# A change to a kernel

A Trainium2 kernel in Tile. Each change is traced through the code before it is run; then its result is given, and at the end why.

## The inputs

From the reference program:

~~~python
D_MODEL = 2048
BATCH = 1
SEQ = 256
DEPTH = 2
CTX_LEN = 256
GRID_W = 64
CHUNK = 128
EPS = 1e-6
A_HEADS = 4
A_DIM = 128
A_WIDTH = A_HEADS * A_DIM
B_HEADS = 8
B_KV_HEADS = 2
HEAD_DIM = 128
B_GROUP = B_HEADS // B_KV_HEADS
B_WIDTH = B_HEADS * HEAD_DIM
B_KV_WIDTH = B_KV_HEADS * HEAD_DIM
WINDOW = 128
ROPE_THETA = 10000.0
ROPE_FREQS = HEAD_DIM // 4
C_GROUPS = 4
C_DIM = 128
C_WIDTH = C_GROUPS * C_DIM
MIX_WIDTH = A_WIDTH + B_WIDTH + C_WIDTH
SPLIT_SIZES = (A_WIDTH, A_WIDTH, A_WIDTH, B_WIDTH, B_KV_WIDTH, B_KV_WIDTH, B_WIDTH, C_WIDTH, C_WIDTH)
IN_COLS = 3 * A_WIDTH + 2 * B_WIDTH + 2 * B_KV_WIDTH + 2 * C_WIDTH
NEG_INF = -1e30
kernel_name = "hybrid_gmlp_swa_fnet_diffusion_trunk"
_drawn_inputs = setup_inputs
def setup_inputs(seed: int = 0) -> dict:
    key = jax.random.key(seed)
    ks = jax.random.split(key, 20)
    nrm = jax.random.normal
    f32 = jnp.float32
    return {
        "x": nrm(ks[0], (BATCH, SEQ, D_MODEL), f32),
        "c": nrm(ks[1], (BATCH, D_MODEL), f32),
        "ctx": nrm(ks[2], (BATCH, CTX_LEN, D_MODEL), f32),
        "c_ctx": nrm(ks[3], (D_MODEL,), f32),
        "w_mod": nrm(ks[4], (DEPTH, D_MODEL, 3 * D_MODEL), f32) * D_MODEL ** -0.5,
        "b_mod": nrm(ks[5], (DEPTH, 3 * D_MODEL), f32) * 0.01,
        "g_pre": 1.0 + 0.01 * nrm(ks[6], (DEPTH, D_MODEL), f32),
        "g_post": 1.0 + 0.01 * nrm(ks[7], (DEPTH, D_MODEL), f32),
        "w_in": nrm(ks[8], (DEPTH, D_MODEL, IN_COLS), f32) * D_MODEL ** -0.5,
        "w_out": nrm(ks[9], (DEPTH, MIX_WIDTH, D_MODEL), f32) * MIX_WIDTH ** -0.5,
        "g_sgu": 1.0 + 0.01 * nrm(ks[10], (DEPTH, A_WIDTH), f32),
        "w_sgu": nrm(ks[11], (DEPTH, A_HEADS, CHUNK, CHUNK), f32) * CHUNK ** -0.5,
        "b_sgu": nrm(ks[12], (DEPTH, A_HEADS, CHUNK), f32) * 0.01,
        "sink": nrm(ks[13], (DEPTH, B_HEADS), f32) * 0.5,
        "w_fourier": nrm(ks[14], (DEPTH, C_GROUPS, C_DIM, C_DIM), f32) * C_DIM ** -0.5,
        "b_fourier": nrm(ks[15], (DEPTH, C_GROUPS, C_DIM), f32) * 0.01,
    }
def setup_inputs(seed=0):
    import zlib
    import numpy as np
    out = dict(_drawn_inputs(seed))
    spreads = {}
    factors = {'b_mod': 3.051,
     'g_pre': 5.301,
     'g_post': 7.411,
     'g_sgu': 8.0,
     'b_sgu': 8.0,
     'sink': 8.0,
     'b_fourier': 8.0}
    for name, (base, spread) in spreads.items():
        noise = np.random.default_rng([zlib.crc32(name.encode()), seed]).standard_normal(out[name].shape)
        drawn = base * np.exp(spread * noise) if base else spread * noise
        out[name] = __import__('jax').numpy.asarray(drawn.astype(out[name].dtype))
    for name, factor in factors.items():
        out[name] = (out[name] * factor).astype(out[name].dtype)
    return out
~~~

## The kernel

This version passes the check below. Parts that the changes do not touch are left out, as marked.

~~~python
from contextlib import ExitStack
import concourse.bass as bass
import concourse.tile as tile
from concourse import mybir
from concourse._compat import with_exitstack
F32 = mybir.dt.float32
F32R = mybir.dt.float32r
BF16 = mybir.dt.bfloat16
AF = mybir.ActivationFunctionType
ALU = mybir.AluOpType
P = 128
D = 2048
KT = D // P
S = 256
T = 2 * S
EPS = 1e-6
SCALE = 128 ** -0.5
NEG = -1e30
ORDER = [0, 1, 2, 3, 12, 13, 14, 15, 4, 5, 6, 7, 8, 9, 10, 11]
PAIRS, ALONE = [0, 2, 4, 6], list(range(8, KT))
COL = dict(au=0, av=512, ag=1024, q=1536, k=2560, v=2816, bg=3072, cx=4096, cg=4608)
def units():
    u = []
    u += [("av", COL["av"], 512, 4 * i, 4) for i in range(4)]
    u += [("au01", COL["au"], 256, 8 * i, 8) for i in range(2)]
    u += [(f"au{h}", COL["au"] + 128 * h, 128, 0, 16) for h in (2, 3)]
    u += [(f"cx{h}", COL["cx"] + 128 * h, 128, 0, 16) for h in range(4)]
    u += [(f"ag{h}", COL["ag"] + 128 * h, 128, 0, 16) for h in range(4)]
    u += [(f"cg{h}", COL["cg"] + 128 * h, 128, 0, 16) for h in range(4)]
    u += [(f"k{h}", COL["k"] + 128 * h, 128, 0, 16) for h in range(2)]
    u += [("v", COL["v"], 256, 8 * i, 8) for i in range(2)]
    u += [(f"q{h}", COL["q"] + 128 * h, 128, 0, 16) for h in range(8)]
    u += [(f"bg{h}", COL["bg"] + 128 * h, 128, 0, 16) for h in range(8)]
    return u
UNITS = units()
UIDX = {}
for _i, _u in enumerate(UNITS):
    UIDX.setdefault(_u[0], []).append(_i)
CONST = [("ident", 128), ("sel", 2), ("selq", 32), ("cos", 256), ("sin", 256), ("cc", 128), ("sc", 128),
         ("m0", 128), ("ct", 256), ("nst", 256)]
COFF, _o = {}, 0
for _n, _w in CONST:
    COFF[_n] = (_o, _w)
    _o += _w
NCONST = _o
NFIRST = 162
NKEEP = COFF["m0"][0]
VEC = [("bmod", 48), ("gpre", 16), ("gpost", 16), ("gsgu", 4), ("bf", 4)]
# ... lines 49 to 52 left out
NVEC = _o
@with_exitstack
def trunk_kernel(ctx: ExitStack, tc: tile.TileContext, xT, xhalf, cT, wss, wsl, wmod, win, wout0, wout1, const, vec, rows,
                 wmat, bs, sink, out):
    nc = tc.nc
    V, A, G, PE, DMA = nc.vector, nc.scalar, nc.gpsimd, nc.tensor, nc.sync
    pool = ctx.enter_context(tc.tile_pool(name="sb", bufs=1))
    psum = ctx.enter_context(tc.tile_pool(name="ps", bufs=1, space=bass.MemoryType.PSUM))
    W2K = 7
    cnt = [0]
    def sb(shape, dt, tag, bufs=1):
        cnt[0] += 1
        return pool.tile(shape, dt, tag=tag, bufs=bufs, name=f"{tag}_{cnt[0]}")
    def w2k(shape, dt=F32):
        return sb(shape, dt, "w2k", W2K)
    def mm_ps(name="mm"):
        cnt[0] += 1
        return psum.tile([P, 512], F32, tag="mm", bufs=6, name=f"ps_{name}_{cnt[0]}")
    def ms_ps(name="ms"):
        cnt[0] += 1
        return psum.tile([P, 512], F32, tag="ms", bufs=2, name=f"ps_{name}_{cnt[0]}")
    ct = sb([P, KT, 2], F32, "ct")
    DMA.dma_start(ct, cT)
    vecs = sb([P, 2, NVEC], F32, "vecs")
    DMA.dma_start(vecs, vec)
    cst = sb([P, NKEEP - P], F32, "cst")
    ones = sb([P, P], F32, "ones")
    V.memset(ones, 1.0)
    mhalf = sb([P, 4], F32, "mhalf")
    V.memset(mhalf, -0.5)
    zero4 = sb([P, 4], F32, "zero4")
    V.memset(zero4, 0.0)
    cs = sb([P, KT, 2], F32, "cs")
    A.activation(cs, ct, AF.Silu)
    cpad = sb([P, KT, 32], F32, "kt0")
    V.memset(cpad, 0.0)
    V.tensor_copy(cpad[:, :, 0:2], cs)
    class low:
        def __init__(self, n):
            self.n = n
        def __enter__(self):
            self.p = tc.cur_priority
            tc.cur_priority = self.p + self.n
        def __exit__(self, *a):
            tc.cur_priority = self.p
    def cc(name):
        o, w = COFF[name]
        return cst[:, o - P:o - P + w]
    def vc(l, name):
        o, w = VOFF[name]
        return vecs[:, l, o:o + w]
    identr = sb([P, P], F32R, "identr")
    ident = identr.bitcast(F32)
    gs = [sb([P, KT, 2], F32, f"gs{l}") for l in range(2)]
    sh = [sb([P, KT, 2], F32, f"sh{l}") for l in range(2)]
    gg0 = sb([P, KT, 2], F32, "gg0")
    g1 = []
    def mod_cols(l, cb, ps8):
        what, j0 = cb // 4, (cb % 4) * 4
        b = vc(l, "bmod")[:, cb * 4:cb * 4 + 4].unsqueeze(2).to_broadcast([P, 4, 2])
        sl = slice(j0, j0 + 4)
        if what == 0:
            V.tensor_tensor(out=sh[l][:, sl], in0=ps8, in1=b, op=ALU.add)
        else:
            dst = (gs[l] if what == 1 else gg0)[:, sl]
            g = vc(l, "gpre" if what == 1 else "gpost")[:, sl].unsqueeze(2).to_broadcast([P, 4, 2])
            V.scalar_tensor_tensor(out=dst, in0=ps8, scalar=1.0 if what == 1 else 0.0, in1=b,
                                   op0=ALU.add, op1=ALU.add)
            V.tensor_tensor(out=dst, in0=dst, in1=g, op=ALU.mult)
    def mod_start(k0, nk):
        ps = ms_ps("mod")
        n = 2 * P * nk
        for kg in range(4):
            src = wss[PAIRS.index(k0), kg] if nk == 2 else wsl[ALONE.index(k0), kg]
            if nk == 1:
                tags = (("mraw", "mraw", "macc", "vv"), ("mg", "mgl", "yo0 yo1", "yo2 yo3"))[k0 % 2][kg]
            else:
                tags = " ".join(f"{t}{8 + 2 * kg + i}" for i in range(2) for t in ("hh", "hl"))
            tags = tags.split()
            ws, step = [], 4 // len(tags)
            for kk, tag in zip(range(0, 4, step), tags):
                w = sb([P, step, n], F32, tag, 2 if tag == "mraw" else 1)
                DMA.dma_start(w, src[:, kk:kk + step])
                ws += [w[:, i] for i in range(step)]
            for kk in range(4):
                PE.matmul(ps[32 * kk:32 * kk + 32, 0:n], cpad[:, kg * 4 + kk], ws[kk], start=kg == 0,
                          stop=kg == 3, tile_position=(0, 32 * kk))
            if kg < 3:
                yield
        r = w2k([P, n])
        V.transpose(r, ps[:, 0:n])
        yield
        ps = ms_ps("modc")
        rv = r.rearrange("p (j q c) -> p j q c", q=4, c=32)
        for q in range(4):
            PE.matmul(ps[32 * q:32 * q + 32, 0:4 * nk], cc("selq"), rv[:, :, q, 0:2], start=True, stop=True,
                      tile_position=(0, 32 * q))
        v = ps[:, 0:4 * nk].rearrange("p (j s) -> p j s", s=2)
        sl = slice(k0, k0 + nk)
        bm = vc(0, "bmod")
        def wide(c):
            return c.unsqueeze(2).to_broadcast([P, nk, 2])
        V.scalar_tensor_tensor(out=gs[0][:, sl], in0=v[:, 0:nk], scalar=1.0, in1=wide(bm[:, 16 + k0:16 + k0 + nk]),
                               op0=ALU.add, op1=ALU.add)
        V.tensor_tensor(out=gs[0][:, sl], in0=gs[0][:, sl], in1=wide(vc(0, "gpre")[:, sl]), op=ALU.mult)
        V.tensor_tensor(out=sh[0][:, sl], in0=v[:, nk:2 * nk], in1=wide(bm[:, sl]), op=ALU.add)
    def mod_dve(l, cb, red):
        acc = sb([P, 2, 512], F32, "macc")
        for kg in range(4):
            for kk in range(4):
                if kk % 2 == 0:
                    w = sb([P, 2, 512], F32, "mraw", 2)
                    DMA.dma_start(w, wmod[(cb - 8) if l == 0 else 4 + cb, kg][:, kk:kk + 2])
                for s in range(2):
                    c = cs[:, kg * 4 + kk, s:s + 1]
                    if kg == 0 and kk == 0:
                        V.tensor_scalar(out=acc[:, s], in0=w[:, kk % 2], scalar1=c, scalar2=None, op0=ALU.mult)
                    else:
                        V.scalar_tensor_tensor(out=acc[:, s], in0=w[:, kk % 2], scalar=c, in1=acc[:, s],
                                               op0=ALU.mult, op1=ALU.add)
                if kk % 2 and (kg < 3 or kk < 3):
                    yield
        t = sb([P, 2, 512], F32, "mraw", 2)
# ... lines 176 to 180 left out
    def mod_four(l, cbs):
        red = sb([P, 4, 2, 16], F32, "red", 2)
        for i, cb in enumerate(cbs):
            yield from mod_dve(l, cb, red[:, i])
        later.add(mod_end(l, cbs, red), 45.0)
    def mod_end(l, cbs, red):
        ps = ms_ps("modc")
        for q in range(4):
            PE.matmul(ps[32 * q:32 * q + 32, 0:32], cc("selq"),
                      red.rearrange("p c s (j q) -> p c s j q", q=4)[:, :, :, :, q], start=True, stop=True,
                      tile_position=(0, 32 * q))
        for i, cb in enumerate(cbs):
            mod_cols(l, cb, ps[:, 8 * i:8 * i + 8].rearrange("p (s j) -> p j s", s=2))
        yield 0.0
    def mod_gate1():
        for c, tag in enumerate(("ctrh", "ctrl", "nstrh", "nstrl")):
            acc = sb([P, 512], F32, tag)
            for kk in range(KT):
                if kk % 2 == 0:
                    w = sb([P, 2, 512], F32, "mraw", 2)
                    DMA.dma_start(w, wmod[12 + c, kk // 4][:, kk % 4:kk % 4 + 2])
                if kk == 0:
                    V.tensor_scalar(out=acc, in0=w[:, 0], scalar1=cs[:, 0, 0:1], scalar2=None, op0=ALU.mult)
                else:
                    V.scalar_tensor_tensor(out=acc, in0=w[:, kk % 2], scalar=cs[:, kk, 0:1], in1=acc,
                                           op0=ALU.mult, op1=ALU.add)
                if kk % 2 and kk < KT - 1:
                    yield
            g1.append(acc)
            yield
    def gate1():
        for c in range(4):
            r = sb([P, 2, 512], F32, "mraw", 2)
            DMA.dma_start(r, rows[None, :, c * 512:(c + 1) * 512].to_broadcast([P, 2, 512]))
            ps = ms_ps("gate")
            PE.matmul(ps, ones, g1[c], start=True, stop=True)
            V.tensor_tensor(out=g1[c], in0=r[:, 0], in1=ps, op=ALU.add)
            V.tensor_tensor(out=g1[c], in0=g1[c], in1=r[:, 1], op=ALU.mult)
            yield YT
    def mod_rest():
        yield from mod_four(0, range(8, 12))
        yield from mod_four(1, range(4, 8))
        yield from mod_four(1, range(0, 4))
        while "acc" not in state:
            yield
        yield from mod_gate1()
    state = {"ctx": [], "phase": "", "owed": 0.0}
    mods = mod_rest()
    LAG = 400
    YF = [5.0, 2.8], [3.8, 3.4]
    RATE = dict(au0=2, cx0=2.2, ag0=2.2, cg0=2.2, k0=2, v0=2, q0=1.8, bg0=2.2, out0=2.8,
                k1=2.5, v1=2.5, q1=1, bg1=2.2)
    NEAR = [1] * 6 + [0] * 6 + [1, 2, 3]
    LOWC = 60
    YT = 2.0
    YH = 2.0
    NX = [4, 2]
    YX, YR = [1.0, 2.0], 0.8
    YQ, YA, YB = [5.5, 6.0], [10.0, 8.0], [3.8, 4.0]
    def pace():
        state["owed"] += RATE.get(state["phase"], 0.0) / 2
        while state["owed"] >= 1:
            state["owed"] -= 1
            with low(LAG), tc.issue_after(W.last.ins):
                next(mods, None)
    class Later:
        def __init__(self):
            self.now, self.tasks = 0.0, []
        def add(self, gen, delay=0.0):
            self.tasks.append([self.now + delay, gen])
        def step(self, t):
            d = next(t[1], None)
            if d is None:
                self.tasks.remove(t)
            else:
                t[0] = max(t[0], self.now) + d
        def tick(self, dt):
            self.now += dt
            for t in list(self.tasks):
                if t[0] <= self.now:
                    self.step(t)
        def flush(self):
            while self.tasks:
                self.step(min(self.tasks, key=lambda t: t[0]))
    later = Later()
    HELD = 3
    NHI, NLO, NRAW = 4, 4, 3
    TAIL = [(("mraw", 2), ("mraw", 2)), (("macc", 1), ("ws bsb", 1)),
            (("yo8 yo9", 1), ("yo10 yo11", 1)), (("yo12 yo13", 1), ("yo14 yo15", 1))]
    BACK = 8
    class Stream:
        AHEAD = 3
        def __init__(self):
            self.src, self.out, self.pos, self.stop = [], [], 0, 0
            self.place, self.behind = {}, {}
            for l in range(2):
                def half(name, i, h):
                    return win[l, UIDX[name][i], h]
                for i in range(2):
                    self.src += [half("av", 2 * i, 0), half("au01", i, 0), half("av", 2 * i, 1),
                                 half("av", 2 * i + 1, 0), half("au01", i, 1), half("av", 2 * i + 1, 1)]
                for i, u in enumerate(UNITS):
                    if u[0] not in ("av", "au01"):
                        self.src += [win[l, i, 0], win[l, i, 1]]
                if l == 0:
                    self.src += [wout0[j, i] for j in range(KT) for i in range(2)]
                else:
                    self.src += [wout1[c, i] for c in range(4) for i in range(8)]
                if l == 0:
                    n = len(self.src) - 2 * HELD
                    self.place[n] = (("mraw", 2), ("mraw", 2))
                    self.place[n + 1] = (("macc", 1), ("mg", 1))
            for i, tags in enumerate(TAIL):
                self.place[len(self.src) - len(TAIL) + i] = tags
        def emit(self):
            tags = self.place.get(len(self.out), (("whi", NHI), ("wlo", NLO)))
            r = sb([P, 1024], F32, "raw", NRAW)
            DMA.dma_start(r, self.src[len(self.out)])
            hi, lo = ([sb([P, 1024 // len(t[0].split())], F32R, tag, t[1]) for tag in t[0].split()] for t in tags)
            with ExitStack() as after:
                for i in self.behind.get(len(self.out), ()):
                    after.enter_context(tc.issue_after(i.ins))
                n = 1024 // max(len(hi), len(lo))
                for i in range(0, 1024, n):
                    c = slice(i, i + n)
                    ph, pl = part((hi, lo), c)
                    A.copy(ph, r[:, c])
                    self.last = V.tensor_tensor(out=pl, in0=r[:, c], in1=ph.bitcast(F32), op=ALU.subtract)
            self.out.append((hi, lo))
        def fetch(self):
            while len(self.out) < min(self.pos + 1 + (NEAR[self.pos] if self.pos < len(NEAR) else self.AHEAD), self.stop or len(self.src)):
                self.emit()
        def next(self):
            self.fetch()
            pace()
            self.pos += 1
            return self.out[self.pos - 1]
    W = Stream()
    def mm3(ps, st, mv, start, stop):
        PE.matmul(ps, st[0], mv[0], start=start, stop=False)
        PE.matmul(ps, st[0], mv[1], start=False, stop=False)
        PE.matmul(ps, st[1], mv[0], start=False, stop=stop)
    def part(w, c):
        def of(t):
            if not isinstance(t, list):
                return t[:, c]
            n = t[0].shape[-1]
            return t[c.start // n][:, c.start % n:c.start % n + c.stop - c.start]
        return of(w[0]), of(w[1])
    split = {}
    def split_into(hi, lo, src):
        A.copy(hi, src)
        V.tensor_tensor(out=lo, in0=src, in1=hi.bitcast(F32), op=ALU.subtract)
        return hi, lo
    def split_of(src, tag):
        n = src.shape[-1]
        return split_into(sb([P, n], F32R, tag + "h"), sb([P, n], F32R, tag + "l"), src)
    def rstd_cols(sums, n, dim):
        t = sb([P, 4], F32, "rs_a", 2)
        V.tensor_scalar(out=t[:, :n], in0=sums, scalar1=1.0 / dim, scalar2=EPS, op0=ALU.mult, op1=ALU.add)
        r = sb([P, 4], F32, "rs_b", 2)
        G.tensor_tensor(out=r[:, :n], in0=t[:, :n], in1=mhalf[:, :n], op=ALU.pow)
        return r
    def rstd_diag(sums, n, dim):
        r = rstd_cols(sums, n, dim)
        dg = w2k([P, n, P])
        for j in range(n):
            V.tensor_scalar(out=dg[:, j], in0=ident, scalar1=r[:, j:j + 1], scalar2=None, op0=ALU.mult)
        return dg
    def col_sums(ps, q, n, start=True, stop=True):
        if start:
            PE.matmul(ps[:, 0:n], ones, zero4[:, 0:n], start=True, stop=False)
        for j in range(n):
            PE.matmul(ps[:, j:j + 1], q[:, j * P:(j + 1) * P], ones[:, 0:1], start=False, stop=stop and j == n - 1)
    def bcast(dg, n):
        ps = ms_ps("rb")
        PE.matmul(ps[:, 0:n * P], ones, dg.rearrange("p a b -> p (a b)"), start=True, stop=True)
        return ps
    yo = [None] * KT
    hh = [None] * KT
    hl = [None] * KT
    def new_h(k):
        hh[k] = sb([P, T], F32R, f"hh{k}")
        hl[k] = sb([P, T], F32R, f"hl{k}")
    def make_h(l, k, rb, streams):
        t = w2k([P, T])
        for s in streams:
            sl = slice(s * S, (s + 1) * S)
            rsl = slice((s - streams[0]) * S, (s - streams[0] + 1) * S)
            V.scalar_tensor_tensor(out=t[:, sl], in0=yo[k][:, sl], scalar=gs[l][:, k, s:s + 1],
                                   in1=rb[:, rsl], op0=ALU.mult, op1=ALU.mult)
        for s in streams:
            sl = slice(s * S, (s + 1) * S)
            first = A.activation(hh[k][:, sl], t[:, sl], AF.Identity, bias=sh[l][:, k, s:s + 1])
        for s in streams:
            sl = slice(s * S, (s + 1) * S)
            last = V.scalar_tensor_tensor(out=hl[k][:, sl], in0=t[:, sl], scalar=sh[l][:, k, s:s + 1],
                                          in1=hh[k][:, sl].bitcast(F32), op0=ALU.add, op1=ALU.subtract)
        return first, last
    def add_sq(acc, src, sl, first):
        if first:
            A.activation(acc[:, sl], src, AF.Square)
        else:
            q = w2k([P, T])
            A.activation(q[:, sl], src, AF.Square)
            V.tensor_tensor(out=acc[:, sl], in0=acc[:, sl], in1=q[:, sl], op=ALU.add)
    FULL, LAT, CTX = slice(0, T), slice(0, S), slice(S, T)
    PASS = 0.648 / T
    def tunit(n, sl=None):
        sl = slice(0, n) if sl is None else sl
        ps = mm_ps("t")
        for k in range(KT):
            if k % 8 == 0:
                w = W.next()
            c = slice((k % 8) * P, (k % 8 + 1) * P)
            mm3(ps[:, sl], part(w, c), (hh[k][:, sl], hl[k][:, sl]), k == 0, k == KT - 1)
            later.tick(PASS * n)
        return ps
    def hold_unit(ws, sl):
        ps = mm_ps("t")
        for k in range(KT):
            c = slice((k % 8) * P, (k % 8 + 1) * P)
            mm3(ps[:, sl], part(ws[k // 8], c), (hh[k][:, sl], hl[k][:, sl]), k == 0, k == KT - 1)
            later.tick(PASS * (sl.stop - sl.start))
        return ps
    blocks = [(k, 2) for k in PAIRS] + [(k, 1) for k in ALONE]
    def layer(l):
        last = l == 1
        n = S if last else T
        nt = n // P
        ysl = (lambda k: yo[k][:, S:T]) if last else (lambda k: yo[k])
        y1 = {}
        if last:
            a = sb([P, 4, 256], F32, "vv")
            c = [sb([P, 2, S], F32, f"kt{j}") for j in range(2)]
            for j in range(4):
                y1[j], y1[12 + j] = a[:, j], c[j // 2][:, j % 2]
        ytmp = (lambda k: y1.get(k)) if last else ysl
        av = [mm_ps("av") for _ in range(nt)]
        au = [mm_ps("au") for _ in range(2)]
        def start_av(k, ts):
            c = slice((k % 2) * 512, (k % 2 + 1) * 512)
            for t in ts:
                sl = slice(t * P, (t + 1) * P)
                mm3(av[t], (hh[k][:, sl], hl[k][:, sl]), part(avw, c), k == 0, k == KT - 1)
        def start_au(k):
            for j in range(2):
                c = slice((k % 4) * 256 + j * P, (k % 4) * 256 + (j + 1) * P)
                mm3(au[j][:, 0:n], part(auw, c), (hh[k][:, 0:n], hl[k][:, 0:n]), k == 0, k == KT - 1)
            later.tick(PASS * 512 * nt + PASS * n * 2)
        for i, (k0, nk) in enumerate(blocks):
            mod = mod_start(*blocks[i + 1]) if l == 0 and i + 1 < len(blocks) else iter(())
            def step():
                next(mod, None)
            for k in range(k0, k0 + nk):
                made = prep_h(l, k)
            if l == 1 and i == 0:
                W.behind = {len(W.out): made, len(W.out) + 1: made}
                with tc.issue_after(made[0].ins), tc.issue_after(made[1].ins):
                    state["late"]()
            if k0 % 2 == 0:
                avw = W.next()
            if k0 % 4 == 0:
                auw = W.next()
            for _ in range(2 if nk == 2 else 4):
                step()
            start_av(k0, range(nt))
            if nk == 2:
                start_au(k0)
                step()
                step()
                start_av(k0 + 1, range(nt // 2))
            step()
            if nk == 2:
                start_av(k0 + 1, range(nt // 2, nt))
            start_au(k0 + nk - 1)
        if l == 0:
            for k in range(KT):
                yo[k] = sb([P, T], F32, f"yo{k}")
            DMA.dma_start(cst[:, NFIRST - P:], const[:, NFIRST:NKEEP])
            with low(LOWC):
                for name in ("m0", "ct", "nst"):
                    o, w = COFF[name]
                    raw = w2k([P, w])
                    DMA.dma_start(raw, const[:, o:o + w])
                    if w == P:
                        split[name] = sb([P, P], F32R, f"{name}r")
                        A.copy(split[name], raw)
                    else:
                        split[name] = split_of(raw, f"{name}r")
        ws = sb([P, 4, P], F32, "ws")
        DMA.dma_start(ws, wmat[l, 0])
        wf = w2k([P, 4, P])
        DMA.dma_start(wf, wmat[l, 1])
        bsb = sb([P, 4, P], F32, "bsb")
        DMA.dma_start(bsb, bs[l][None].to_broadcast([P, 4, P]))
        skb = sb([P, 8], F32, "skb")
        DMA.dma_start(skb, sink[l][None].to_broadcast([P, 8]))
        nskb = sb([P, 8], F32, "nskb")
        V.tensor_scalar(out=nskb, in0=skb, scalar1=-1.0, scalar2=None, op0=ALU.mult)
        def branch_a():
            vt = [w2k([P, 512]) for _ in range(nt)]
            ss = sb([P, 4], F32, "ss")
            for j in range(2):
                A.activation(ytmp(j), au[j][:, 0:n], AF.Gelu_apprx_tanh)
            for t in range(nt):
                A.activation(vt[t], av[t], AF.Gelu_apprx_tanh)
            for t in range(nt):
                A.activation(av[t], vt[t], AF.Square, accum_out=ss[:, t:t + 1])
            r = rstd_cols(ss[:, 0:nt], nt, 512)
            for t in range(nt):
                V.tensor_scalar(out=vt[t], in0=vt[t], scalar1=r[:, t:t + 1], scalar2=None, op0=ALU.mult)
            yield 12.0 if l == 0 else 7.0
            for h in range(4):
                ps = ms_ps("mix")
                for t in range(nt):
                    PE.matmul(ps[:, t * P:(t + 1) * P], vt[t][:, h * P:(h + 1) * P], ws[:, h], start=True, stop=True)
                m = w2k([P, nt, P])
                V.scalar_tensor_tensor(out=m, in0=ps[:, 0:n].rearrange("p (t q) -> p t q", q=P),
                                       scalar=vc(l, "gsgu")[:, h:h + 1],
                                       in1=bsb[:, h].unsqueeze(1).to_broadcast([P, nt, P]),
                                       op0=ALU.mult, op1=ALU.add)
                V.tensor_tensor(out=ytmp(h), in0=ytmp(h), in1=m.rearrange("p t q -> p (t q)"), op=ALU.mult)
                yield (12.0 if h == 1 else 2.0) if l == 0 else (7.0 if h == 1 else 2.0)
        mg = sb([P, 4, 2, P], F32R, "mg"), sb([P, 4, 2, P], F32R, "mgl")
        def fourier_mats():
            for j, nm in enumerate(("cc", "sc")):
                ps = ms_ps("mg")
                PE.matmul(ps, cc(nm), wf.rearrange("p g d -> p (g d)"), start=True, stop=True)
                split_into(mg[0][:, :, j], mg[1][:, :, j], ps.rearrange("p (g d) -> p g d", d=P))
            yield 0.0
        def fourier(g, ps):
            e = w2k([P, n // S, 2, P])
            p2 = ps[:, 0:n].rearrange("p (s t) -> p s t", t=S)
            A.copy(e[:, :, :, 0:1], ps[:, 0:n].rearrange("p (s j t) -> p s j t", j=2, t=P)[:, :, :, 0:1])
            back = w2k([P, n // S, P])
            A.copy(back, p2[:, :, P:S])
            for j, op in enumerate((ALU.add, ALU.subtract)):
                V.tensor_tensor(out=e[:, :, j, 1:P], in0=p2[:, :, 1:P], in1=back[:, :, P - 1:0:-1], op=op)
            x = split_into(w2k([P, n], F32R), w2k([P, n], F32R), e.rearrange("p s j t -> p (s j t)"))
            yield YF[l][0]
            z = mm_ps("z")
            mgg = [m[:, g].rearrange("p a b -> p (a b)") for m in mg]
            for s in range(n // S):
                a = ms_ps("f1")
                for j in range(2):
                    t = 2 * s + j
                    mm3(a[:, j * 256:(j + 1) * 256], part(x, slice(t * P, (t + 1) * P)), mgg, True, True)
                a1 = w2k([P, 2, P], F32R), w2k([P, 2, P], F32R)
                split_into(*a1, a.rearrange("p (q d) -> p q d", d=P)[:, 0::3])
                split_into(a1[0][0:1, 1], a1[1][0:1, 1], a[0:1, 256:384])
                yield YF[l][1]
                zs = z[:, s * S:(s + 1) * S]
                for j, nm in enumerate(("ct", "nst")):
                    mm3(zs, [m[:, j] for m in a1], split[nm], j == 0, j == 1)
            A.activation(ytmp(12 + g), z[:, 0:n], AF.Identity, bias=vc(l, "bf")[:, g:g + 1])
        def rope(hi, lo, ps):
            nrot[0] += 1
            rot = rots[nrot[0] % 4]
            for a in range(4):
                b = a ^ 1
                A.copy(rot[32 * a:32 * a + 32], ps[32 * b:32 * b + 32, 0:S])
            t = w2k([P, S])
            V.tensor_tensor(out=t, in0=ps[:, 0:S], in1=cc("cos"), op=ALU.mult)
# ... lines 545 to 549 left out
        kt, vv = [], None
        rots, nrot = [], [0]
        def attention(h, ps):
# ... lines 553 to 588 left out
            for i, (s, w) in enumerate(sc):
                for b in range(T // w):
                    c = i + b
                    A.activation(prob[i][:, b * w:(b + 1) * w], prob[i][:, b * w:(b + 1) * w], AF.Copy,
                                 scale=den[:, c:c + 1])
            yield YA[l]
            o, pts = None, []
            def pv(half):
                for j in range(2):
                    kk = 2 * half + j
                    dst, kv = (o[:, LAT], kk) if half < 2 else (o[:, CTX], 2 + j)
                    mm3(dst, part(vv, slice(kv * 256 + g * P, kv * 256 + (g + 1) * P)),
                        part(pts[half], slice(j * S, (j + 1) * S)), kk in (0, 4), kk in (3, 5))
            halves = 2 if last else 3
            for half in range(halves):
                tp = ms_ps("tp")
                for j in range(2):
                    for b in range(2):
                        kk = 2 * half + j
                        src = prob[b][:, kk * P:(kk + 1) * P] if half < 2 else \
                            prob[2][:, b * S + j * P:b * S + (j + 1) * P]
                        PE.transpose(tp[:, (2 * j + b) * P:(2 * j + b + 1) * P], src, ident)
                pts.append(split_into(w2k([P, 512], F32R), w2k([P, 512], F32R), tp))
                if half == 0:
                    o = mm_ps("o")
                else:
                    pv(half - 1)
                yield YB[l]
            pv(halves - 1)
            A.copy(ysl(4 + h), o[:, 0:n])
        def gate(k, ps):
            assert not last or k in state["ctx"]
            th = w2k([P, n])
            A.activation(th, ps[:, 0:n], AF.Tanh, scale=0.5)
            V.scalar_tensor_tensor(out=th, in0=th, scalar=1.0, in1=ps[:, 0:n], op0=ALU.add, op1=ALU.mult)
            V.scalar_tensor_tensor(out=ysl(k), in0=th, scalar=0.5, in1=ysl(k) if 4 <= k < 12 else ytmp(k), op0=ALU.mult, op1=ALU.mult)
        later.add(branch_a())
        later.add(fourier_mats(), 3.0)
        later.tick(0.0)
        state["phase"] = f"au{l}"
        for h in (2, 3):
            ps = tunit(n)
            A.activation(ytmp(h), ps[:, 0:n], AF.Gelu_apprx_tanh)
        after_start(l)
        state["phase"] = f"cx{l}"
        for g in range(4):
            ps = tunit(n)
            later.add(fourier(g, ps))
            later.tick(0.0)
        state["phase"] = f"ag{l}"
        for h in range(4):
            ps = tunit(n)
            gate(h, ps)
        state["phase"] = f"cg{l}"
        for g in range(4):
            ps = tunit(n)
            gate(12 + g, ps)
        if last:
            later.flush()
        r = sb([P, 4, S], F32, "mgl")
        state["phase"] = f"k{l}"
        rots += [r[:, i] for i in range(4)]
# ... lines 651 to 654 left out
        state["phase"] = f"v{l}"
        vv = sb([P, 1024], F32R, "vv"), sb([P, 1024], F32R, "mg")
        vps = [mm_ps("v") for _ in range(4)]
        for k in range(KT):
            if k % 4 == 0:
                w = W.next()
            c = slice((k % 4) * 256, (k % 4 + 1) * 256)
            for t in range(4):
                ts = slice(t * P, (t + 1) * P)
                mm3(vps[t][:, 0:256], (hh[k][:, ts], hl[k][:, ts]), part(w, c), k == 0, k == KT - 1)
        for t in range(4):
            split_into(*part(vv, slice(t * 256, (t + 1) * 256)), vps[t][:, 0:256])
        state["phase"] = f"q{l}"
        for h in range(8):
# ... lines 669 to 678 left out
        src = [ysl(k) for k in range(KT)]
# ... lines 680 to 683 left out
    def o_evac(j, ps, o, acc, streams, first):
        for s in streams:
            sl = slice(s * S, (s + 1) * S)
            A.activation(o[:, sl], ps[:, sl], AF.Copy, scale=gg0[:, j, s:s + 1])
        sl = slice(streams[0] * S, (streams[-1] + 1) * S)
        add_sq(acc, ps[:, sl], sl, first)
    def out_proj():
        acc = sb([P, T], F32, "acc")
        state["phase"] = "out0"
        for j in range(KT - HELD):
            ps = tunit(T)
            yo[j] = sb([P, T], F32, f"yo{j}")
            o_evac(j, ps, yo[j], acc, [0, 1], j == 0)
        held = []
        W.stop = len(W.src) // 2
        state["phase"] = ""
        for j in range(KT - HELD, KT):
            held.append([W.next(), W.next()])
            ps = hold_unit(held[-1], LAT)
            yo[j] = sb([P, T], F32, f"yo{j}")
            o_evac(j, ps, yo[j], acc, [0], False)
        later.add(boundary(0, acc), 1.0)
        for j in range(KT - HELD, KT):
            ps = hold_unit(held[j - KT + HELD], CTX)
            if j < KT - 1:
                with low(200):
                    o_evac(j, ps, yo[j], acc, [1], False)
        state["late"] = lambda: o_evac(KT - 1, ps, yo[KT - 1], acc, [1], False)
        W.stop = 0
        later.flush()
        return acc
    def finish():
        x1 = {}
        def turn():
            for j, tag in enumerate(("vv", "mg", "mgl", "kt0 kt1")):
                tag = tag.split()
                tl = [sb([P, 2 // len(tag), 512], F32, t) for t in tag]
                for t in range(2):
                    x1[j, t] = tl[0][:, t] if len(tl) == 1 else tl[t][:, 0]
                    ps = ms_ps("x1")
                    for i in range(4):
                        PE.transpose(ps[:, i * P:(i + 1) * P], yo[4 * j + i][:, t * P:(t + 1) * P], ident)
                    A.copy(x1[j, t], ps)
                    yield YT
# ... lines 728 to 732 left out
        def products(c, k, t, ps):
            ts = slice(t * P, (t + 1) * P)
            mm3(ps, (hh[k][:, ts], hl[k][:, ts]), part(w[k // 2], slice((k % 2) * 512, (k % 2 + 1) * 512)),
                k == 0, k == KT - 1)
        def evac(c, t, ps):
            gy[c, t] = sb([P, 512], F32, f"yo{2 * c + t}")
            A.activation(w2k([P, 512]), ps, AF.Square, accum_out=sums[:, t, c:c + 1])
            if c < 3:
                V.tensor_tensor(out=gy[c, t], in0=ps, in1=g1[c], op=ALU.mult)
            if c == 2:
                V.tensor_reduce(out=tot[:, t:t + 1], in_=sums[:, t, 0:3], axis=mybir.AxisListType.X, op=ALU.add)
                V.tensor_scalar(out=tot[:, t:t + 1], in0=tot[:, t:t + 1], scalar1=1.0 / D, scalar2=EPS,
                                op0=ALU.mult, op1=ALU.add)
# ... lines 746 to 779 left out
    def boundary(s, acc):
        sl = slice(s * S, (s + 1) * S)
        x0s = []
        def load():
            x0s.append(sb([P, 4, S], F32, "raw", NRAW))
            DMA.dma_start(x0s[-1], xhalf[s, len(x0s) - 1])
        for _ in range(2):
# ... lines 787 to 798 left out
        for k in range(KT):
# ... lines 800 to 807 left out
            if k % NX[s] == NX[s] - 1:
                yield YX[s]
                for i, q in enumerate(pend):
                    kk = k + 1 - len(pend) + i
                    c = slice(32 * (kk % 4), 32 * (kk % 4) + 32)
                    PE.matmul(cs_ps[c, 0:S], ones[:, 0:32], q, start=kk < 4, stop=kk >= KT - 4,
                              tile_position=(0, 32 * (kk % 4)))
                pend = []
        row = w2k([P, S])
        V.tensor_copy(row, cs_ps[:, 0:S])
        yield YR
        ps = ms_ps("rs")
        for j in range(2):
            PE.matmul(ps[:, j:j + 1], row[:, j * P:(j + 1) * P], cc("sel")[:, 0:1], start=True, stop=True)
        dg = rstd_diag(ps[:, 0:2], 2, D)
        yield 2.4
        rb = bcast(dg, 2)
        r = sb([P, S], F32, "rbs", 2)
        V.tensor_copy(r, rb[:, 0:S])
        rbs[s] = r
    def prep_h(l, k):
        new_h(k)
        if l == 0:
            return make_h(0, k, rb0, [0, 1])
        return make_h(1, k, rbs[0], [0])
    def after_start(l):
        if l == 1:
            later.add(boundary_ctx())
    LOWB = 100
    def lowered(gen):
        while True:
            with low(LOWB):
                d = next(gen, None)
            if d is None:
                return
            yield d
    def boundary_ctx():
        yield from lowered(boundary(1, state["acc"]))
        for i, k in enumerate(ORDER):
            with low(LOWB):
                make_h(1, k, rbs[1], [1])
            state["ctx"].append(k)
            if i % 2:
                yield YH
    with tc.manual_schedule(engines={mybir.EngineType.PE}):
        raw = w2k([P, NFIRST])
        DMA.dma_start(raw, const[:, 0:NFIRST])
        A.copy(identr, raw[:, 0:P])
        A.copy(cst[:, 0:NFIRST - P], raw[:, P:])
        for k in range(KT):
            yo[k] = sb([P, T], F32, f"yo{k}")
            DMA.dma_start(yo[k], xT[k])
        acc0 = sb([P, T], F32, "acc")
        for k in range(KT):
            add_sq(acc0, yo[k], FULL, k == 0)
        m = mod_start(*blocks[0])
        next(m)
        ps = ms_ps("rs")
        col_sums(ps, acc0, 4)
        dg = rstd_diag(ps[:, 0:4], 4, D)
        next(m)
        rb = bcast(dg, 4)
        rb0 = w2k([P, T])
        V.tensor_copy(rb0, rb)
        next(m)
        W.emit()
        W.emit()
        list(m)
        layer(0)
        state["acc"] = out_proj()
        layer(1)
        finish()
def _consts():
    import numpy as np
    f = np.float32
    t, d = np.arange(S), np.arange(P)
    freqs = (f(10000.0) ** (-np.arange(32, dtype=f) / f(32))).astype(f)
    pos = np.stack([t // 64, t % 64]).astype(f)
    ang = (pos[:, :, None] * freqs).astype(f)
    axis, half, fr = d // 64, (d // 32) % 2, d % 32
    a = ang[axis, :, fr]
    cos, sin = np.cos(a), np.sin(a) * np.where(half == 0, -1.0, 1.0)[:, None]
    i, j = np.arange(P)[:, None], np.arange(P)[None, :]
    m0 = np.where(j <= i, 0.0, NEG)
    w = 2 * np.pi * ((i * j) % P) / P
    u = 2 * np.pi * ((t[:, None] * t[None, :]) % S) / S
    nrm = 1.0 / np.sqrt(S * P)
    ctm, nst = np.cos(u[:P]) * nrm, -np.sin(u[:P]) * nrm
    nst[0] = np.cos(u[P]) * nrm
    sel = np.stack([d % 32 == 0, d % 32 == 1], 1)
    selq = np.where(i % 32 == np.arange(32)[None, :], 1.0, 0.0)
    tab = dict(cos=cos, sin=sin, ident=np.eye(P), m0=m0, cc=np.cos(w), sc=np.sin(w), ct=ctm, nst=nst,
               sel=sel, selq=selq)
    return np.concatenate([tab[n].astype(f) for n, _ in CONST], 1)
def kernel(x, c, ctx, c_ctx, w_mod, b_mod, g_pre, g_post, w_in, w_out, g_sgu, w_sgu, b_sgu, sink,
# ... lines 903 to 908 left out
    A = np.ascontiguousarray
# ... lines 910 to 913 left out
    arrays = {
        "xT": A(np.concatenate([xs[0], xs[1]], 1).reshape(KT, P, T)),
        "xhalf": A(xs.reshape(2, 4, 4, P, S).transpose(0, 1, 3, 2, 4)),
        "cT": A(np.stack([c[0], c_ctx]).reshape(2, KT, P).transpose(2, 1, 0)),
        "wss": A(w_mod[0, :, :2 * D].reshape(4, 4, P, 2, 8, 256)[:, :, :, ::-1, [k // 2 for k in PAIRS]]
                 .transpose(4, 0, 2, 1, 3, 5).reshape(len(PAIRS), 4, P, 4, 512)),
        "wsl": A(w_mod[0, :, :2 * D].reshape(4, 4, P, 2, KT, P)[:, :, :, ::-1, ALONE]
                 .transpose(4, 0, 2, 1, 3, 5).reshape(len(ALONE), 4, P, 4, 256)),
# ... lines 922 to 939 left out
    for name, a in arrays.items():
        ins[f"in_{name}_dram"] = a
        args.append(nc.dram_tensor(f"in_{name}_dram", a.shape, _mybir.dt.from_np(a.dtype), kind="ExternalInput").ap())
    args.append(nc.dram_tensor("out_0_dram", (S, D), _mybir.dt.from_np(np.dtype("float32")),
# ... lines 944 to 950 left out
~~~

## The check

Each version is built for the chip and then run in the instruction-level simulator with its race detector on. The run must end, and the outputs must be finite and agree with the reference within bounds. A version can fail by a data race, a semaphore race, a deadlock, NaN or inf, wrong values, a read of memory that it has not written, or a refusal by the build. The simulator fills memory that was never written with NaN and refuses most reads of bytes that still belong to an earlier tile. Tile gives a tile its slot at its first write; tiles of one tag take their slots in the order in which the code first writes them, while other ready work may be reordered; a deadlock over slots is found when the kernel is built. The race detector takes semaphore waits and drains, with what follows from them, as order. Queue order serves between TensorE's matmuls and transposes, except in the row-tile case below; on another engine it does not order a compute instruction's write after an earlier compute instruction's read, whatever the distance. It also counts as data races, when nothing orders them, two engines on one PSUM bank and 32-partition quadrant, reads included; two matmuls from different row tiles of one tiling mode into one bank and quadrant; and two Pool instructions in which different Q7 cores both read or both write the same 16 partitions, the cores being counted from each operand's start partition. A wait on an engine's compute instruction covers its earlier compute instructions. Most reads of SBUF or PSUM bytes last written under another tensor's name are refused, padding included.

## Change 1, to the kernel above

~~~diff
--- before.py
+++ after.py
@@ -17,7 +17,7 @@
 SCALE = 128 ** -0.5
 NEG = -1e30
 ORDER = [0, 1, 2, 3, 12, 13, 14, 15, 4, 5, 6, 7, 8, 9, 10, 11]
-PAIRS, ALONE = [0, 2, 4, 6], list(range(8, KT))
+PAIRS, ALONE = [0], list(range(KT))
 COL = dict(au=0, av=512, ag=1024, q=1536, k=2560, v=2816, bg=3072, cx=4096, cg=4608)
 def units():
     u = []
@@ -71,10 +71,13 @@
     def ms_ps(name="ms"):
         cnt[0] += 1
         return psum.tile([P, 512], F32, tag="ms", bufs=2, name=f"ps_{name}_{cnt[0]}")
-    ct = sb([P, KT, 2], F32, "ct")
-    DMA.dma_start(ct, cT)
+    yo = [sb([P, T], F32, f"yo{k}") for k in range(KT)]
+    for k in range(KT):
+        DMA.dma_start(yo[k], xT[k])
+        if k == 0:
+            ct = sb([P, KT, 2], F32, "ct")
+            DMA.dma_start(ct, cT)
     vecs = sb([P, 2, NVEC], F32, "vecs")
-    DMA.dma_start(vecs, vec)
     cst = sb([P, NKEEP - P], F32, "cst")
     ones = sb([P, P], F32, "ones")
     V.memset(ones, 1.0)
@@ -125,7 +128,8 @@
         for kg in range(4):
             src = wss[PAIRS.index(k0), kg] if nk == 2 else wsl[ALONE.index(k0), kg]
             if nk == 1:
-                tags = (("mraw", "mraw", "macc", "vv"), ("mg", "mgl", "yo0 yo1", "yo2 yo3"))[k0 % 2][kg]
+                odd = ("hh14 hl14", "hh15 hl15") if k0 < 8 else ("yo0 yo1", "yo2 yo3")
+                tags = (("mraw", "mraw", "macc", "vv"), ("mg", "mgl") + odd)[k0 % 2][kg]
             else:
                 tags = " ".join(f"{t}{8 + 2 * kg + i}" for i in range(2) for t in ("hh", "hl"))
             tags = tags.split()
@@ -230,7 +234,7 @@
     YF = [5.0, 2.8], [3.8, 3.4]
     RATE = dict(au0=2, cx0=2.2, ag0=2.2, cg0=2.2, k0=2, v0=2, q0=1.8, bg0=2.2, out0=2.8,
                 k1=2.5, v1=2.5, q1=1, bg1=2.2)
-    NEAR = [1] * 6 + [0] * 6 + [1, 2, 3]
+    NEAR = [1] * 7 + [0] * 7 + [1, 2, 3]
     LOWC = 60
     YT = 2.0
     YH = 2.0
@@ -267,6 +271,7 @@
     NHI, NLO, NRAW = 4, 4, 3
     TAIL = [(("mraw", 2), ("mraw", 2)), (("macc", 1), ("ws bsb", 1)),
             (("yo8 yo9", 1), ("yo10 yo11", 1)), (("yo12 yo13", 1), ("yo14 yo15", 1))]
+    AU2 = [(("hh12 hl12", 1), ("hh13 hl13", 1)), (("yo4 yo5", 1), ("yo6 yo7", 1))]
     BACK = 8
     class Stream:
         AHEAD = 3
@@ -277,10 +282,13 @@
                 def half(name, i, h):
                     return win[l, UIDX[name][i], h]
                 for i in range(2):
-                    self.src += [half("av", 2 * i, 0), half("au01", i, 0), half("av", 2 * i, 1),
+                    third = [half("au2", 0, i)] if l == 0 else []
+                    if l == 0:
+                        self.place[len(self.src) + 2] = AU2[i]
+                    self.src += [half("av", 2 * i, 0), half("au01", i, 0), *third, half("av", 2 * i, 1),
                                  half("av", 2 * i + 1, 0), half("au01", i, 1), half("av", 2 * i + 1, 1)]
                 for i, u in enumerate(UNITS):
-                    if u[0] not in ("av", "au01"):
+                    if u[0] not in ("av", "au01") + ("au2",) * (l == 0):
                         self.src += [win[l, i, 0], win[l, i, 1]]
                 if l == 0:
                     self.src += [wout0[j, i] for j in range(KT) for i in range(2)]
@@ -356,7 +364,6 @@
         ps = ms_ps("rb")
         PE.matmul(ps[:, 0:n * P], ones, dg.rearrange("p a b -> p (a b)"), start=True, stop=True)
         return ps
-    yo = [None] * KT
     hh = [None] * KT
     hl = [None] * KT
     def new_h(k):
@@ -403,7 +410,7 @@
             mm3(ps[:, sl], part(ws[k // 8], c), (hh[k][:, sl], hl[k][:, sl]), k == 0, k == KT - 1)
             later.tick(PASS * (sl.stop - sl.start))
         return ps
-    blocks = [(k, 2) for k in PAIRS] + [(k, 1) for k in ALONE]
+    blocks = [(k, 1) for k in ALONE]
     def layer(l):
         last = l == 1
         n = S if last else T
@@ -417,7 +424,7 @@
                 y1[j], y1[12 + j] = a[:, j], c[j // 2][:, j % 2]
         ytmp = (lambda k: y1.get(k)) if last else ysl
         av = [mm_ps("av") for _ in range(nt)]
-        au = [mm_ps("au") for _ in range(2)]
+        au = [mm_ps("au") for _ in range(2)] + [ms_ps("au") for _ in range(1 - l)]
         def start_av(k, ts):
             c = slice((k % 2) * 512, (k % 2 + 1) * 512)
             for t in ts:
@@ -427,6 +434,8 @@
             for j in range(2):
                 c = slice((k % 4) * 256 + j * P, (k % 4) * 256 + (j + 1) * P)
                 mm3(au[j][:, 0:n], part(auw, c), (hh[k][:, 0:n], hl[k][:, 0:n]), k == 0, k == KT - 1)
+            if l == 0:
+                mm3(au[2], part(au2w, slice((k % 8) * P, (k % 8 + 1) * P)), (hh[k], hl[k]), k == 0, k == KT - 1)
             later.tick(PASS * 512 * nt + PASS * n * 2)
         for i, (k0, nk) in enumerate(blocks):
             mod = mod_start(*blocks[i + 1]) if l == 0 and i + 1 < len(blocks) else iter(())
@@ -442,6 +451,8 @@
                 avw = W.next()
             if k0 % 4 == 0:
                 auw = W.next()
+            if k0 % 8 == 0 and l == 0:
+                au2w = W.next()
             for _ in range(2 if nk == 2 else 4):
                 step()
             start_av(k0, range(nt))
@@ -481,7 +492,7 @@
         def branch_a():
             vt = [w2k([P, 512]) for _ in range(nt)]
             ss = sb([P, 4], F32, "ss")
-            for j in range(2):
+            for j in range(len(au)):
                 A.activation(ytmp(j), au[j][:, 0:n], AF.Gelu_apprx_tanh)
             for t in range(nt):
                 A.activation(vt[t], av[t], AF.Gelu_apprx_tanh)
@@ -626,7 +637,7 @@
         later.add(fourier_mats(), 3.0)
         later.tick(0.0)
         state["phase"] = f"au{l}"
-        for h in (2, 3):
+        for h in range(len(au), 4):
             ps = tunit(n)
             A.activation(ytmp(h), ps[:, 0:n], AF.Gelu_apprx_tanh)
         after_start(l)
@@ -852,14 +863,12 @@
     with tc.manual_schedule(engines={mybir.EngineType.PE}):
         raw = w2k([P, NFIRST])
         DMA.dma_start(raw, const[:, 0:NFIRST])
-        A.copy(identr, raw[:, 0:P])
-        A.copy(cst[:, 0:NFIRST - P], raw[:, P:])
-        for k in range(KT):
-            yo[k] = sb([P, T], F32, f"yo{k}")
-            DMA.dma_start(yo[k], xT[k])
+        DMA.dma_start(vecs, vec)
         acc0 = sb([P, T], F32, "acc")
         for k in range(KT):
             add_sq(acc0, yo[k], FULL, k == 0)
+        A.copy(identr, raw[:, 0:P])
+        A.copy(cst[:, 0:NFIRST - P], raw[:, P:])
         m = mod_start(*blocks[0])
         next(m)
         ps = ms_ps("rs")
@@ -870,8 +879,8 @@
         rb0 = w2k([P, T])
         V.tensor_copy(rb0, rb)
         next(m)
-        W.emit()
-        W.emit()
+        for _ in range(3):
+            W.emit()
         list(m)
         layer(0)
         state["acc"] = out_proj()
~~~

### Trace

1. The diff, hunk by hunk.
- `PAIRS`/`ALONE`: `wss` becomes one pair, `wsl` becomes 16 columns.
- Head: the `xT` loads into tags `yo0`..`yo15` and `ct` go first; the `vecs` DMA moves down.
- `mod_start`: odd `k0 < 8` takes `hh14 hl14`, `hh15 hl15`.
- `NEAR`: 7 ones, then 7 zeros.
- `AU2`: two weight halves in `hh12..hl13` and `yo4..yo7`.
- `Stream.src`: for layer 0 the `au2` halves move to indices 2 and 9.
- `blocks`: sixteen single blocks, both layers.
- `au`: a third accumulator in tag `ms` for layer 0; `start_au` gets its product; `au2w` is fetched at k0 = 0 and 8.
- `branch_a`: Gelu over `len(au)`.
- The `tunit` loop becomes `range(len(au), 4)`: only h = 3 in layer 0.
- Prologue: the `identr`/`cst` copies follow the squares; three `W.emit()` calls.

2. Host arrays. `[k // 2 for k in PAIRS]` is `[0]`, so `wss` reshapes to (1, 4, 128, 4, 512). `wsl` becomes (16, 4, 128, 4, 256). `wsl[ALONE.index(k0), kg]` is in range for every k0. The shapes agree.

3. Moved reads. `vecs` is first read by `vc(0, "bmod")` near the end of `mod_start`, after its DMA. `ident` is first read in `rstd_diag` and `cst` first through `cc("selq")`; both come after the moved copies. Each read has its writer ahead of it.

4. Is the stream consumed in order? k0 = 0 takes indices 0, 1, 2 (av, au01, au2); k0 = 2 takes 3; k0 = 4 takes 4, 5; k0 = 6 takes 6; k0 = 8 takes 7, 8, 9; k0 = 14 takes 13. `self.place[len(self.src) + 2]` gives 2 and 9, the au2 indices. Each half is 8 k's of 128 columns; k % 8 = 4 starts at 512, which `part` maps to the second 512-wide tile. Order and widths match.

5. Borrowed tags. `hh12..hl13` serve k = 0..7 and are next written by `prep_h(0, 12)` and `prep_h(0, 13)`. `hh14..hl15` serve `mod_start` up to k0 = 7. `yo4..yo7` are taken by emit 9 at k0 = 8, after `make_h` read them for k = 4..7. `yo0..yo3` are scratch from k0 = 9. All earlier readers precede in the code.

6. Does the third `au` starve tag `ms` (2 slots) in the blocks? It is first written in `start_au(0)`, after `modc` of block 1. Then each `mod` uses the other slot, `V.transpose(r, ps[:, 0:n])` frees it, and `modc` follows. No transpose depends on a later matmul, so the blocks proceed. Four `step()` calls plus one finish each generator (three yields, the transpose yield, the end), so `gs` and `sh` are written before the next `make_h`.

7. Layer 1. `made` now comes from k = 0 rather than k = 1. `late` needs one `mm` slot beside 2 av and 2 au: 5 of 6. The emission that needs a fifth `whi` slot waits for k = 1; `prep_h(1, 1)` uses other tags and may be scheduled ahead. No cycle there.

8. The shorter `au0` phase moves the clock of `later`. One layer-0 tick is `PASS * n` = 0.648, and a `tunit` is 16 ticks, 10.368. With 0 at `later.add(branch_a())`: before, two au units and `cx0` put `fourier(0)` at tick 48. Now one au unit and `cx0` put it at tick 32, time 20.736.

9. `branch_a` on that clock. The first step yields 12.0, so h = 0 runs at tick 19 (12.312). Adding 2.0 puts h = 1 at tick 23 (14.904). Adding 12.0 gives 26.904, so h = 2 runs at tick 42 (27.216). Adding 2.0 gives 29.216, so h = 3 runs at tick 46 (29.808). Every `vt[t]` is read by `vt[t][:, h * P:(h + 1) * P]` up to h = 3, so four `w2k` slots are held until the matmuls of tick 46. Before the change that preceded tick 48; now it does not precede `fourier(0)`.

10. `fourier(0)` on that clock. At tick 32 it writes `e`, `back`, and then the two `x` tiles, all `w2k`. `back` is dead once `e` is complete, so the count is 4 vt + e + 2 x = 7 = `W2K`: just enough. `e` then frees, leaving 6. `yield YF[l][0]` is 5.0, so it resumes at tick 40 (25.92): z, the `f1` matmuls for s = 0, then `a1 = w2k(...), w2k(...)`. The high part takes slot 7; the low part needs an eighth. `wf` ended with `fourier_mats` at 3.0 and the raw constants end with their own splits, so neither alters this minimum.

11. Which release could serve it? The holders are four `vt`, both `x`, and the `a1` high part. `x` is read again for s = 1 (t = 2, 3). The next resume is 25.92 + 2.8 = 28.72, tick 45: first `mm3(zs, [m[:, j] for m in a1], ...)` for s = 0, which reads `a1` low, then the `f1` matmuls for s = 1. The h = 3 mix comes at tick 46. PE is under `manual_schedule`, so it issues in code order: `zs` for s = 0, `f1` for s = 1, mix h = 3. `zs` waits for `a1` low; `a1` low waits for a slot released only by the `f1` or mix matmuls behind `zs`. That is a cycle.

12. Could reordering elsewhere break it? `m` for h = 2 (tick 42) is the next `w2k` tile after `a1` low and cannot pass it in first-write order; it frees nothing anyway. The high part of `a1` is read by `zs` too. Pool and DMA work hold none of these slots. PE order and the slot count of 7 are fixed by the code, so no schedule gets out.

13. Remaining places. The h = 3 Gelu is issued at tick 16, before its multiply at tick 46, and gates come later still. Pacing loses two mod steps of roughly a hundred; the tail of `mod_dve` is left out, and the verdict does not rest on it.

14. Ranking: addresses, shapes and orders in the blocks hold. The one certain fault is the `w2k` cycle in layer 0 between `branch_a`'s `vt` tiles and `fourier(0)`'s `a1`, because `fourier(0)` now begins a unit earlier with `W2K = 7` unchanged. It should be found when the kernel is built, as a deadlock over slots.

Verdict before the run: it deadlocks (chance of passing: 4 in 100).

### Result

The version deadlocked.

~~~text
DeadlockException: Deadlock detected!
Tile skb_1261_7168 (needed by I-7169, InstDMACopy from kernel.py::489) is waiting for a slot of tag 'skb' of pool 'sb' (bufs=1); all of that tag's slots are held by skb_310_1397.
Tile whi_386_1763 (needed by I-1765, InstTensorCopy from kernel.py::315) is waiting for a slot of tag 'whi' of pool 'sb' (bufs=4); all of that tag's slots are held by whi_345_1532, whi_353_1584, whi_362_1631, whi_370_1681.
Tile w2k_368_1674 (needed by I-1676, InstTensorTensor from kernel.py::341) is waiting for a slot of tag 'w2k' of pool 'sb' (bufs=7); all of that tag's slots are held by w2k_314_1403, w2k_315_1404, w2k_316_1405, w2k_317_1406, w2k_358_1624, w2k_359_1625, w2k_367_1673.
Tile raw_415_1947 (needed by I-1948, InstDMACopy from kernel.py::306) is waiting for a slot of tag 'raw' of pool 'sb' (bufs=3); all of that tag's slots are held by raw_385_1761, raw_393_1818, raw_406_1889.
If the tiles on a line above must be live at the same time, raise bufs= for their tag or give some of them another tag.
  line 954, in kernel: with _tile.TileContext(nc) as tc:
~~~

## Trying a fix

Steps 9 to 11 found it: w2k_314 to 317 are `vt`, w2k_358 and 359 `x`, w2k_367 the high part of `a1`, and w2k_368 its low part, wanted at line 341. The repair must issue mix h = 3 after its Gelu at tick 16 but before `fourier(0)` at tick 32.

~~~diff
--- before.py
+++ after.py
@@ -513,5 +513,5 @@
                                        op0=ALU.mult, op1=ALU.add)
                 V.tensor_tensor(out=ytmp(h), in0=ytmp(h), in1=m.rearrange("p t q -> p (t q)"), op=ALU.mult)
-                yield (12.0 if h == 1 else 2.0) if l == 0 else (7.0 if h == 1 else 2.0)
+                yield 2.0 if l == 0 else (7.0 if h == 1 else 2.0)
         mg = sb([P, 4, 2, P], F32R, "mg"), sb([P, 4, 2, P], F32R, "mgl")
         def fourier_mats():
~~~

Layer 0 now mixes at ticks 19, 23, 27 and 31, so all four `vt` are released by matmuls ahead of `fourier(0)` on the TensorE queue, and both parts of `a1` find slots. The h = 3 multiply still follows its Gelu at tick 16. The margin before tick 32 is one tick. Layer 1 keeps its delays; its single blocks, and the two mod steps lost by pacing, remain the risk that the first deadlock may have hidden. Chance of passing: 84 in 100.

The patched version passed the check.

The run confirms the tick-31 mix and the layer-1 blocks for the check; nothing ran on a chip. The patch cures the fault by timing and gives up only the longer layer-0 wait after h = 1. "Must issue mix h = 3 ... before `fourier(0)` at tick 32" is too strong: the low part of `a1` is first wanted at tick 40, so a mix between the two could also serve. The patched mix stands one tick before `fourier(0)` and nine before that request, and `W2K` stays at 7.

## Why change 1 failed

The deciding rule, from the code and the opening's rule on slots, is that a tile waiting for a slot needs a release that does not stand, in fixed PE order, behind that tile's own reader. Before the change, two `tunit` calls ahead of `cx0` protected these lines: `fourier(0)` began at tick 48, after the h = 3 mix at tick 46 had issued the last read of `vt`.

On a chip. The build stops while the instructions are being ordered, so no program exists and nothing reaches a chip.

The trace in hindsight. Steps 8 to 12 decided it, and their arithmetic recounts: 32 × 0.648 = 20.736, the resumes fall at ticks 40 and 45, and 4 + 2 + 1 = 7. Step 7 closed layer 1 partly on a guess, that `prep_h(1, 1)` "may be scheduled ahead"; the pass of the patched version, whose one edit changes only a layer-0 delay, settles that doubt for the check. The same pass supports steps 2 to 6 on layouts, borrowed tags and the third `ms` accumulator. Step 13 rightly set aside the left-out tail of `mod_dve`.

To carry over. When a change removes work that advances a clock for interleaved generators, recompute the tick of every resume, and at each new allocation count the shared tag's live tiles. Then check whether the matmul that would release one stands, in fixed PE order, behind the matmul that needs the new tile.
